# A change to a kernel

A Trainium2 kernel in raw Bass. Each change is traced through the code before it is run; then its result is given, and at the end why.

## The inputs

From the reference program:

~~~python
D_MODEL = 1024
BATCH = 1
SEQ = 256
DEPTH = 1
D_MIX = D_MODEL
RWKV_WIDTH = D_MIX // 2
RWKV_HEAD_DIM = 64
RWKV_HEADS = RWKV_WIDTH // RWKV_HEAD_DIM
DECAY_LORA = 64
ICLR_LORA = 64
GATE_LORA = 128
GLA_V_WIDTH = D_MIX - RWKV_WIDTH
GLA_HEADS = 4
GLA_DV = GLA_V_WIDTH // GLA_HEADS
GLA_DK = GLA_DV // 2
GLA_K_WIDTH = GLA_HEADS * GLA_DK
GLA_GATE_LORA = 16
GLA_TAU = 16.0
GLA_CHUNK = 16
N_GROUPS = 4
EXPERTS_PER_GROUP = 8
N_EXPERTS = N_GROUPS * EXPERTS_PER_GROUP
TOP_K = 2
D_EXPERT = 512
MOE_BLOCK = 128
RMS_EPS = 1e-6
RWKV_GN_EPS = 64e-5
RWKV_SPLITS = (RWKV_WIDTH, RWKV_WIDTH, RWKV_WIDTH, DECAY_LORA, DECAY_LORA, ICLR_LORA, ICLR_LORA, GATE_LORA)
GLA_SPLITS = (GLA_K_WIDTH, GLA_K_WIDTH, GLA_V_WIDTH, GLA_GATE_LORA, GLA_GATE_LORA, GLA_V_WIDTH)
RWKV_COLS = sum(RWKV_SPLITS)
D_IN_PROJ = RWKV_COLS + sum(GLA_SPLITS)
DEPTH_2 = 2
N_EVEN = (DEPTH_2 + 1) // 2
N_ODD = DEPTH_2 // 2
Q_BLOCK = 128
EPS = 1e-6
SB_HEADS = 8
SB_HEAD_DIM = 64
MLA_HEADS = 8
def setup_inputs(seed=0):
    out = dict(first_inputs(seed))
    for name, value in second_inputs(seed + 1).items():
        if name != "x":
            out[name + "_2"] = value
    return out
def setup_inputs(seed=0):
    import zlib
    import numpy as np
    out = dict(_drawn_inputs(seed))
    spreads = {}
    factors = {'rw_ln_b': 4.122,
     'moe_b_coarse': 3.5,
     'moe_b_fine': 3.016,
     'att_q_latent_norm_2': 5.425,
     'att_kv_latent_norm_2': 3.754,
     'att_q_norm_2': 3.385,
     'att_k_norm_2': 4.162,
     'ssm_norm_2': 42.958,
     'ssm_a_re_2': 200.0,
     'dffn_norm_2': 5.68,
     'moe_norm_2': 4.348,
     'ssm_a_im_2': 2.9,
     'ssm_log_dt_2': 2.913,
     'ssm_b_re_2': 2.863,
     'ssm_b_im_2': 3.255,
     'ssm_c_re_2': 2.995,
     'ssm_c_im_2': 2.827}
    for name, (base, spread) in spreads.items():
        noise = np.random.default_rng([zlib.crc32(name.encode()), seed]).standard_normal(out[name].shape)
        drawn = base * np.exp(spread * noise) if base else spread * noise
        out[name] = jnp.asarray(drawn.astype(out[name].dtype))
    for name, factor in factors.items():
        out[name] = (out[name] * factor).astype(out[name].dtype)
    return out
~~~

## The kernel

This version passes the check below. Parts that the changes do not touch are left out, as marked.

~~~python
from contextlib import ExitStack
import numpy as np
import concourse.bass as bass
from concourse import mybir
F32 = mybir.dt.float32
ALU = mybir.AluOpType
ACT = mybir.ActivationFunctionType
AXX = mybir.AxisListType.X
P = 128
T = 256
TT = T // P
D = 1024
KT = D // P
CH = 64
NCH = T // CH
HD = 64
NH = 8
HP = NH // 2
NLEV = 6
DIRS = 2
W = NH * HD
EXPM = float(np.exp(np.float32(-0.5)))
EPS = 1e-6
GN_EPS = 64e-5
RW_COLS = 1920
GL_Q = RW_COLS
GL_V = GL_Q + 512
GL_GATE = GL_V + 512
GL_OG = GL_GATE + 32
AT_V = 1024
AT_CQ = 1536
AT_KR = AT_CQ + 256 + 128
MR, MN, MQK = 32, 64, 96
N_E1, F1 = 32, 512
N_E2, F2 = 8, 3584
FC = 512
NFC = F2 // FC
CAP = P
HALF = CAP // 2
PAR = {}
# ... lines 41 to 46 left out
NPAR = _n
ROW = {}
# ... lines 49 to 53 left out
NROW = _n
def constants():
# ... lines 56 to 71 left out
    k["reset"] = np.concatenate([np.tile(t % CH != 0, (P, 1)), np.tile(t % CH != CH - 1, (P, 1))], 1)
    k["iota"] = np.tile(np.arange(CAP), (P, 1))
# ... lines 74 to 84 left out
CONST_COLS = {n: a.shape[1] for n, a in constants().items()}
# ... lines 86 to 90 left out
NCONST = _n
class Ring:
    def __init__(self, banks, filled, emptied, stages):
        self.banks, self.filled, self.emptied = banks, filled, emptied
        self.at, n = {}, 0
        for name, count in stages:
            self.at[name] = n
            n += count
        self.total = n
    def bank(self, n):
        return self.banks[n % 4]
    def claim(self, pe, n):
        if n >= 4:
            pe.wait_ge(self.emptied, n - 3)
        return self.banks[n % 4]
    def take(self, eng, n):
        eng.wait_ge(self.filled, n + 1)
        return self.banks[n % 4]
    def landed(self, eng, n):
        eng.wait_ge(self.emptied, n + 1)
class Own:
    def __init__(self, eng, sem):
        self.eng, self.sem, self.n = eng, sem, 0
    def __call__(self, ins):
        ins.then_inc(self.sem, 1)
        self.n += 1
        return self.n
    def settle(self):
        if self.n:
            self.eng.wait_ge(self.sem, self.n)
def block_kernel(nc, a, out):
    ctx = ExitStack()
    with ctx:
        def sb(name, shape, dt=F32, stack=None):
            return (stack or ctx).enter_context(nc.sbuf_tensor(name, shape, dt))
        def sem(name):
            return ctx.enter_context(nc.semaphore(name))
# ... lines 128 to 135 left out
        def pcol(name, i=0, n=1):
            o = PAR[name][0] + i
            return par[:, o:o + n]
        def row(name):
            o, n = ROW[name]
            return rows[:, o:o + n]
        def cst(name, i=0, n=None):
            o, m = C0[name]
            n = m if n is None else n
            return con[:, o + i * n:o + i * n + n]
        ident = cst("ident")
        psum = [ctx.enter_context(nc.psum_tensor(f"ps{i}", [P, 512], F32)) for i in range(8)]
# ... lines 148 to 183 left out
        AR = sb("AR", [P, 4, TT, 2, P], stack=rw)
        BK = sb("BK", [P, 2, 4, T], stack=rw)
        BKh = sb("BKh", [P, 2, 4, T], stack=rw)
        BKt = sb("BKt", [P, 2, W], stack=rw)
        AM = sb("AM", [P, NH, P], stack=rw)
        LN = sb("LN", [P, NH, 2, P], stack=rw)
        MQ = sb("MQ", [P, NH, 2, P], stack=rw)
        L1 = sb("L1", [P, NH, P], stack=rw)
        X = sca[:, 0, :].rearrange("p (h c) -> p h c", h=NH)
        XT = sca[:, 1, :].rearrange("p (h c) -> p h c", h=NH)
        WM = sca[:, 2, :].rearrange("p (h c) -> p h c", h=NH)
        TAM = L1
        Rf = sb("Rf", [P, TT, 4, P], stack=rw)
        GT = sb("GT", [P, NCH, 4, HD], stack=rw)
        Hc = sb("Hc", [P, NCH, 4, HD], stack=rw)
        S = sb("S", [P, NCH, 4, HD], stack=rw)
# ... lines 200 to 249 left out
        over = sb("over", [P, 1], mybir.dt.int32, stack=ffn)
        sel = sb("sel", [P, 2, TT, CAP], stack=ffn)
        selT = sb("selT", [CAP, T], stack=ffn)
        xgT = sb("xgT", [P, 2, KT, CAP], stack=ffn)
        sgx = sb("sgx", [CAP, FC], stack=ffn)
        hsb = sb("hsb", [CAP, FC], stack=ffn)
        hTs = sb("hTs", [P, 4, CAP], stack=ffn)
        yacc = sb("yacc", [CAP, D], stack=ffn)
        ffn.close()
# ... lines 259 to 298 left out
        route_known = sem("route_known")
        gu_read = sem("gu_read")
        down_read = sem("down_read")
        s5_arg = sem("s5_arg")
        s5_val = sem("s5_val")
        s5_mat = sem("s5_mat")
        s5_h = sem("s5_h")
        y_sum = sem("y_sum")
        y_gelu = sem("y_gelu")
        glu_sig = sem("glu_sig")
        out_ready = sem("out_ready")
        out_done = sem("out_done")
        inv_items = 4 + 4 + 2 + (NLEV - 1) * 2 + (NLEV - 2) * 2 + (NLEV - 1) * 2 + 4
        V = Ring(psum[0:4], v_filled, v_emptied, [
            ("ln1", 4), ("gl_z", 2)]
            + [(f"gl{d}_{n}", c) for d in range(DIRS) for n, c in (("q", 2), ("h", 2), ("y", 2))]
            + [("rw_p", 8), ("kk", 2)]
            + [(f"rw{d}_{n}", c) for d in range(DIRS) for n, c in (("t0", inv_items), ("t1", inv_items), ("s", 2), ("y", 2))]
            + [("bonus", 1), ("gate", 2), ("mixT", 4), ("wout", 4), ("ln2", 4), ("route1", 1), ("rank1", 1),
               ("att", 4), ("lat", 2), ("q_up", 4), ("kv_up", 4), ("heads", 3 * NH), ("wout2", 4),
               ("dffn", 4), ("ffn", 4 * NFC), ("ssm", 4), ("u", 2), ("s5", 24), ("glu", 4),
               ("moe", 4), ("route2", 1), ("rank2", 1)])
        S_ = Ring(psum[4:8], s_filled, s_emptied, [
            ("gl_qk", 2), ("gl_v", 2), ("gl_g", 1), ("gl_og", 2), ("gl0_kt", 1), ("gl1_kt", 1),
            ("vt", 2)]
            + [(f"rw{d}_{n}", c) for d in range(DIRS) for n, c in (("lora", 4), ("t0", 8), ("t1", 8))]
            + [("lat", 2), ("sqk", 4), ("sv", 2), ("headsT", 8)]
            + [("pair", 4 * HP)]
            + [("ffn", 4 * NFC), ("glu", 4)])
        class Experts:
            def __init__(self, name, count, nfc, used, last_s, twos=None):
                self.name, self.count, self.nfc, self.used, self.last_s = name, count, nfc, used, last_s
                self.twos = twos
                self.pair = name == "twos"
                self.hid_filled, self.hid_emptied = sem(name + "_hid_filled"), sem(name + "_hid_emptied")
                self.out_filled, self.out_emptied = sem(name + "_out_filled"), sem(name + "_out_emptied")
                self.dense_silu = sem(name + "_dense_silu")
                self.x_filled, self.x_emptied = sem(name + "_x_filled"), sem(name + "_x_emptied")
                self.y_filled, self.y_emptied = sem(name + "_y_filled"), sem(name + "_y_emptied")
                self.z_filled, self.z_emptied = sem(name + "_z_filled"), sem(name + "_z_emptied")
                self.silu, self.sel_ready = sem(name + "_silu"), sem(name + "_sel_ready")
                self.sel_weighted = sem(name + "_sel_weighted")
                full = self.items(False, False)
                self.len = len(full)
                self.first_len = self.len - 1
                self.back = {n: i - self.len for i, n in enumerate(full)}
            def items(self, first, last):
                out = []
                for c in range(self.nfc):
                    out += [f"gate{c}"] + [f"hT{c}"] * (not (first and c == 0)) + [f"up{c}"]
                    if c == self.nfc - 1 and not last:
                        out += ["ga", "gb"]
                    if c == min(1, self.nfc - 1):
                        out += ["selT"]
                return out
            def walk(self, eng, expert):
                expert(0, 0, 2, True, False)
                base = 2 + self.first_len
                with eng.Fori(0, self.count // 2 - 1) as i:
                    expert(i, 1, base + 2 * self.len * i, False, False)
                    expert(i, 2, base + 2 * self.len * i + self.len, False, False)
                i = self.count // 2 - 1
                expert(i, 1, base + 2 * self.len * i, False, True)
                return base + 2 * self.len * i + self.len - 2
            def phase(self, k, first):
                return 2 if first else (2 + self.first_len + (self.len if k == 2 else 0)) % 4
        loads, uses = {}, [0] * 6
        def use(name, i):
            uses[i] += 1
            loads[name] = (i, uses[i])
        for n, i in (("g0", 0), ("g1", 1), ("g2", 2), ("g3", 0), ("r0", 1), ("r1", 2), ("r2", 0), ("r3", 1),
                     ("o0", 2), ("o1", 0)):
            use(n, i)
        moe1_use = list(uses)
        uses = [u + N_E1 // 2 for u in uses]
        for n, i in (("a3", 0), ("a0", 1), ("a1", 2), ("a2", 3), ("p0", 4), ("p1", 5)):
            use(n, i)
        ffn_use = list(uses)
        for u in range(NFC):
            for j in range(3):
                use(f"f{u}_{j}", 3 * (u % 2) + j)
        for n, i in (("s0", 3), ("s1", 4), ("s2", 5)):
            use(n, i)
        moe2_use = list(uses)
        moe1_twos = Experts("twos", N_E1 // 2, 1, moe1_use, S_.at["rw1_t1"] + 7)
        moe1 = Experts("moe1", N_E1, 1, moe1_use, S_.at["rw1_t1"] + 7, moe1_twos)
        moe2 = Experts("moe2", N_E2, NFC, moe2_use, S_.at["glu"] + 3)
# ... lines 386 to 398 left out
        def scores_item(kind, h):
            return V.at["heads"] + 3 * h + ("stick", "latent", "sums").index(kind)
        def pair_item(kind, hp):
            return S_.at["pair"] + 4 * hp + ("turned0", "turned1", "stick", "latent").index(kind)
        def s5_item(kind, i):
            return V.at["s5"] + (2 * i + max(i - 1, 0) if kind == "in" else (23 if i == 7 else 3 * i + 4))
        def arrived(eng, name):
            i, n = loads[name]
            eng.wait_ge(slot_in[i], 16 * n)
            return slot[i]
        win = a["w_in"][0].rearrange("(t p) n -> p t n", p=P)
        ROOTS = ["ln1", "gla", "kk", "gn", "ln2", "lnf", "att", "lat", "heads", "dffn", "ssm", "moe"]
        NORMS = ["ln1", "ln2", "att", "dffn", "ssm", "moe"]
        block = ctx.enter_context(nc.Block())
        @block.sync
        def _(sp):
            def load(name, src, ring=None, item=None):
                if isinstance(ring, Ring):
                    sp.wait_ge(ring.filled, item + 1)
                elif ring is not None:
                    sp.wait_ge(ring, item)
                i, n = loads[name]
                sp.dma_start(slot[i][:, 0:src.shape[1], 0:src.shape[2]], src).then_inc(slot_in[i], 16)
# ... lines 422 to 441 left out
            def unit(parity, gate, up, down, vwait, swait):
                s = 3 * parity
                if vwait is not None:
                    sp.wait_ge(gu_read, vwait)
                sp.dma_start(slot[s][:], gate.rearrange("(t p) n -> p t n", p=P)).then_inc(slot_in[s], 16)
                sp.dma_start(slot[s + 1][:], up.rearrange("(t p) n -> p t n", p=P)).then_inc(slot_in[s + 1], 16)
                if swait is not None:
                    sp.wait_ge(down_read, swait)
                sp.dma_start(slot[s + 2][:].rearrange("p a b -> p (a b)").rearrange("p (t n) -> p t n", t=4),
                             down.rearrange("(t p) n -> p t n", p=P)).then_inc(slot_in[s + 2], 16)
# ... lines 452 to 455 left out
            def pair_of_units(experts_, free):
                for part in range(3):
                    if free is not None and part != 1:
                        sp.wait_ge(down_read if part else gu_read, free)
                    for m, e in enumerate(experts_):
                        w = (g1, u1, d1)[part][bass.ds(e, 1), :, :].rearrange("o k n -> (o k) n") \
                            if free is not None else (g1, u1, d1)[part][e]
                        o = slot[3 * m + part]
                        if part == 2:
# ... lines 465 to 471 left out
            aw = a["att_w_in_2"][0].rearrange("(t p) n -> p t n", p=P)
            load("a3", aw[:, :, 1536:1952], gu_read, N_E1)
            load("a0", aw[:, :, 0:512])
            load("a1", aw[:, :, 512:1024], down_read, N_E1)
# ... lines 476 to 483 left out
            for u in range(NFC):
# ... lines 485 to 495 left out
                unit(u % 2, fg[:, c], fu[:, c], fd[c, :], vw, sw)
            load("s0", a["ssm_w_in_2"][0].rearrange("(t p) n -> p t n", p=P), gu_read, N_E1 + NFC - 1)
            glu = a["ssm_w_glu_2"][0].rearrange("(t p) n -> p t n", p=P)
            for n, k in (("s1", 0), ("s2", 1)):
# ... lines 500 to 521 left out
        def _(pe):
            def mm(o, l, r, start=True, stop=True):
                return nc.tensor.matmul(o, l, r, start=start, stop=stop)
            def turn(n):
                for j in range(4):
                    b = V.claim(pe, n + j)
                    for k in range(2):
                        for t in range(TT):
                            c = (2 * j + k) * P
                            last = nc.tensor.transpose(b[:, k * T + t * P:k * T + t * P + P],
                                                       xn[:, t, c:c + P], ident)
                    last.then_inc(V.filled, 1)
            def project_T(o, w, c, width=P):
                for k in range(KT):
                    last = mm(o, w[:, k, c:c + width], hT[:, k, :], k == 0, k == KT - 1)
                return last
            def project(o, w, t, c, n):
                for k in range(KT):
                    last = mm(o, hT[:, k, t * P:t * P + P], w[:, k, c:c + n], k == 0, k == KT - 1)
                return last
# ... lines 542 to 777 left out
            pe.wait_ge(mixed, 2)
            turn(V.at["mixT"])
            V.landed(pe, V.at["mixT"] + 3)
            def out_proj(names, n):
                for c, name in enumerate(names):
                    w = arrived(pe, name)
                    for t in range(TT):
                        project(V.claim(pe, n + 2 * c + t)[:, :], w, t, 0, 512).then_inc(V.filled, 1)
            out_proj(("o0", "o1"), V.at["wout"])
            def expert(parity, loaded, hid, out_, vn, sn):
                vf, ve, vp = hid
                sf, se, sp_ = out_
                gate, up, down = slot[3 * parity:3 * parity + 3]
                down = down[:].rearrange("p a b -> p (a b)").rearrange("p (t n) -> p t n", t=4)
                pe.wait_ge(slot_in[3 * parity], 16 * loaded[0])
                pe.wait_ge(slot_in[3 * parity + 1], 16 * loaded[1])
                for f in range(4):
                    pe.wait_ge(ve, vn + f - 3)
                    b = V.bank(vp + f)
                    project_T(b[:, 0:T], gate, f * P)
                    project_T(b[:, T:2 * T], up, f * P).then_inc(vf, 1)
                pe.wait_ge(slot_in[3 * parity + 2], 16 * loaded[2])
                pe.wait_ge(ve, vn + 4)
                for t in range(TT):
                    for c in range(2):
                        pe.wait_ge(se, sn + 2 * t + c - 3)
                        b = S_.bank(sp_ + 2 * t + c)
                        for f in range(4):
                            last = mm(b[:, :], hact[:, parity, f, t * P:t * P + P],
                                      down[:, f, c * 512:c * 512 + 512], f == 0, f == 3)
                        last.then_inc(sf, 1)
            def dense(x):
                with pe.Fori(0, x.count * x.nfc // 2) as i:
                    for s in range(2):
                        k = [x.used[3 * s + j] + i + 1 for j in range(3)]
                        expert(s, k, (x.hid_filled, x.hid_emptied, 0), (x.out_filled, x.out_emptied, 0),
                               8 * i + 4 * s + 4, 8 * i + 4 * s + 4)
            def gathered(x):
                columns = [(m, slice(m * HALF, m * HALF + HALF)) for m in range(2)] if x.pair else [(0, slice(0, CAP))]
                def hidden(bank, b, half, parity, arrived_):
                    js = (half, 3 + half) if x.pair else (3 * parity + half,)
                    for j, count in zip(js, arrived_):
                        pe.wait_ge(slot_in[j], 16 * count)
                    for q in range(KT):
                        for m, c_ in columns:
                            last = mm(psum[bank % 4][c_, :], xgT[:, b, q, c_], slot[js[m]][:, q, :], q == 0, q == KT - 1)
                    last.then_inc(x.x_filled, 1)
                def gather(n, b, bank):
                    for j in range(2):
                        if n is not None:
                            pe.wait_ge(x.x_emptied, n + j - 3)
                        o = psum[(bank + j) % 4]
                        for k in range(4):
                            c = (4 * j + k) * P
                            for t in range(TT):
                                last = mm(o[:, k * CAP:k * CAP + CAP], xn[:, t, c:c + P], sel[:, b, t, :],
                                          t == 0, t == 1)
                        last.then_inc(x.x_filled, 1)
                def turn_hidden(n, bank, up_item):
                    pe.wait_ge(x.x_emptied, up_item + 1)
                    o = psum[bank % 4]
                    for f in range(4):
                        last = nc.tensor.transpose(o[:, f * CAP:f * CAP + CAP], hsb[:, f * P:f * P + P], ident)
                    last.then_inc(x.x_filled, 1)
                def down_proj(n, c, parity, arrived_, before):
                    js = (2, 5) if x.pair else (3 * parity + 2,)
                    w = [slot[j][:].rearrange("p a b -> p (a b)").rearrange("p (t n) -> p t n", t=4) for j in js]
                    for j, count in zip(js, arrived_):
                        pe.wait_ge(slot_in[j], 16 * count)
                    pe.wait_ge(x.x_emptied, n + 1)
                    if c == 0 and before is not None:
                        pe.wait_ge(x.y_emptied, 2 * before + 2)
                    for h in range(2):
                        for f in range(4):
                            for m, c_ in columns:
                                last = mm(psum[4 + h][c_, :], hTs[:, f, c_], w[m][:, f, h * 512:h * 512 + 512],
                                          c == 0 and f == 0, c == x.nfc - 1 and f == 3)
                        if c == x.nfc - 1:
                            last.then_inc(x.y_filled, 1)
                def scatter(e):
                    pe.wait_ge(x.y_emptied, 2 * e + 4)
                    for j in range(4):
                        pe.wait_ge(x.z_emptied, 4 * e + j + 1)
                        t, c = j // 2, j % 2
                        mm(psum[6 + j % 2][:, :], selT[:, t * P:t * P + P],
                           yacc[:, c * 512:c * 512 + 512]).then_inc(x.z_filled, 1)
                def loaded(i, k, c, j):
                    if x.pair:
                        return [x.used[3 * m + j] + 2 * i + k + 1 for m in range(2)]
                    u = k * x.nfc + c
                    return [x.used[3 * (u % 2) + j] + x.nfc * i + u // 2 + 1]
                def one(i, k, base, first, last):
                    at = {n: j for j, n in enumerate(x.items(first, last))}
                    ph = x.phase(k, first)
                    b = k % 2
                    e = 2 * i + k
                    for c in range(x.nfc):
                        par = (k * x.nfc + c) % 2
                        n = base + at[f"gate{c}"]
                        if c == 0:
                            pe.wait_ge(x.x_emptied, 2 if first else base + x.back["gb"] + 1)
                        if not (first and c == 0):
                            pe.wait_ge(x.x_emptied, n - 3)
                        hidden(ph + at[f"gate{c}"], b, 0, par, loaded(i, k, c, 0))
                        if f"hT{c}" in at:
                            n = base + at[f"hT{c}"]
                            pe.wait_ge(x.x_emptied, n - 3)
                            turn_hidden(n, ph + at[f"hT{c}"],
                                        base + (at[f"up{c - 1}"] if c else x.back[f"up{x.nfc - 1}"]))
                        n = base + at[f"up{c}"]
                        if not (first and c == 0):
                            pe.wait_ge(x.x_emptied, n - 3)
                        hidden(ph + at[f"up{c}"], b, 1, par, loaded(i, k, c, 1))
                        if f"hT{c}" in at:
                            ki, cc = (k, c - 1) if c else (k - 1, x.nfc - 1)
                            down_proj(base + at[f"hT{c}"], cc, 1 - par,
                                      loaded(i, ki, cc, 2), (e if c else e - 1) if not first else None)
                        if c == x.nfc - 1 and not last:
                            pe.wait_ge(x.sel_ready, e + 2)
                            gather(base + at["ga"], 1 - b, ph + at["ga"])
                        if c == min(1, x.nfc - 1):
                            if not first:
                                scatter(e - 1)
                            pe.wait_ge(x.x_emptied, base + at["selT"] - 3)
                            if x.pair:
                                pe.wait_ge(x.sel_weighted, e + 1)
                            o = psum[(ph + at["selT"]) % 4]
                            for t in range(TT):
                                r = nc.tensor.transpose(o[:, t * P:t * P + P], sel[:, b, t, :], ident)
                            r.then_inc(x.x_filled, 1)
                pe.wait_ge(x.sel_ready, 1)
                gather(None, 0, 0)
                n = x.walk(pe, one)
                pe.wait_ge(x.x_emptied, n - 3)
                up_item = n - len(x.items(False, True)) + x.items(False, True).index(f"up{x.nfc - 1}")
                turn_hidden(n, x.phase(1, False) + len(x.items(False, True)), up_item)
                i = x.count // 2 - 1
                down_proj(n, x.nfc - 1, (x.nfc + x.nfc - 1) % 2, loaded(i, 1, x.nfc - 1, 2), x.count - 1)
                scatter(x.count - 1)
            def experts(x, rank_item):
                pe.wait_ge(ranked, 1 if x is moe1 else 2)
                b = V.claim(pe, rank_item)
                n = x.count
                mm(b[:, 0:n], cst("before"), msk[:, 0, 0:n])
                mm(b[:, n:2 * n], cst("before"), msk[:, 1, 0:n], True, False)
                mm(b[:, n:2 * n], cst("ones"), msk[:, 0, 0:n], False, True)
                mm(b[:, 2 * n:3 * n], cst("ones"), msk[:, 0, 0:n], True, False)
                mm(b[:, 2 * n:3 * n], cst("ones"), msk[:, 1, 0:n], False, True).then_inc(V.filled, 1)
                V.landed(pe, rank_item)
                S_.landed(pe, x.last_s)
                either(pe, x, dense, gathered)
            pe.wait_ge(normed, 2)
            turn(V.at["ln2"])
            V.landed(pe, V.at["ln2"] + 3)
            pe.wait_ge(router_in, 16)
            b = V.claim(pe, V.at["route1"])
            for t in range(TT):
                last = project(b[:, t * 36:t * 36 + 36], wr, t, 0, 36)
            last.then_inc(V.filled, 1)
            experts(moe1, V.at["rank1"])
            pe.wait_ge(normed, 3)
            turn(V.at["att"])
            V.landed(pe, V.at["att"] + 3)
            w = arrived(pe, "a3")
            for t in range(TT):
                project(S_.claim(pe, S_.at["lat"] + t)[:, 0:416], w, t, 0, 416).then_inc(S_.filled, 1)
            for i in range(2):
                w = arrived(pe, f"a{i}")
                for j in range(2):
                    b = S_.claim(pe, S_.at["sqk"] + 2 * i + j)
                    for k in range(2):
                        last = project_T(b[:, k * T:k * T + T], w, (2 * j + k) * P)
                    last.then_inc(S_.filled, 1)
            pe.wait_ge(lat_ready, 1)
            for j in range(2):
                b = V.claim(pe, V.at["lat"] + j)
                for k in range(2 - j):
                    for t in range(TT):
                        c = (2 * j + k) * P
                        last = nc.tensor.transpose(b[:, k * T + t * P:k * T + t * P + P], lat[:, t, c:c + P], ident)
                last.then_inc(V.filled, 1)
            V.landed(pe, V.at["lat"] + 1)
# ... lines 960 to 974 left out
            pe.wait_ge(heads_ready, 1)
            for i, src in enumerate((qh, kh)):
                for j in range(4):
                    b = S_.claim(pe, S_.at["headsT"] + 4 * i + j)
                    for k in range(2):
                        for t in range(TT):
                            last = nc.tensor.transpose(b[0:MQK, k * T + t * P:k * T + t * P + P],
                                                       src[:, t, 2 * j + k, :], ident)
                    last.then_inc(S_.filled, 1)
            def scores(h):
                o, hp = 64 * (h % 2), h // 2
                b = V.claim(pe, scores_item("stick", h))
                mm(b[:, 0:T], sqkT[o:o + 64, 4 + hp, 0:P], sqkT[o:o + 64, hp, :])
                mm(b[:, T:T + P], sqkT[o:o + 64, 4 + hp, P:T], sqkT[o:o + 64, hp, P:T]).then_inc(V.filled, 1)
                b = V.claim(pe, scores_item("latent", h))
                mm(b[:, 0:P], qhT[:, h, 0:P], khT[:, h, 0:P])
                mm(b[:, P:3 * P], qhT[:, h, P:T], khT[:, h, :]).then_inc(V.filled, 1)
            S_.landed(pe, S_.at["headsT"] + 7)
            scores(0)
            for h in range(NH):
# ... lines 995 to 997 left out
                mm(b[:, 0:P], cst("after"), lf[:, 0:P])
                mm(b[:, P:T], cst("after"), lf[:, P:T], True, False)
                mm(b[:, P:T], cst("ones"), lf[:, T:T + P], False, True)
                mm(b[:, T:T + P], cst("after"), lf[:, T:T + P]).then_inc(V.filled, 1)
                if h + 1 < NH:
# ... lines 1003 to 1005 left out
                for k in range(3):
                    last = nc.tensor.transpose(b[:, k * P:k * P + P], mp[:, k * P:k * P + P], ident)
                last.then_inc(S_.filled, 1)
                if h % 2 == 0:
                    pair = S_.claim(pe, pair_item("stick", hp))
                pe.wait_ge(w_ready, h + 1)
                mm(pair[o:o + 64, 0:T], sV[:, 0, h * 64:h * 64 + 64], wT[:, 0:T], True, False)
                last = mm(pair[o:o + 64, P:T], sV[:, 1, h * 64:h * 64 + 64], wT[:, T:T + P], False, True)
                if h % 2 == 0:
                    last.then_inc(w_read, 1)
# ... lines 1016 to 1019 left out
                for k in range(2):
                    o = 64 * k
                    src = pTt[:, k, :]
                    mm(b[o:o + 64, 0:T], mV[:, 0, h - 1 + k, :], src[:, 0:T], True, False)
                    last = mm(b[o:o + 64, P:T], mV[:, 1, h - 1 + k, :], src[:, T:T + P], False, True)
                last.then_inc(S_.filled, 1)
            S_.landed(pe, pair_item("latent", HP - 1))
            out_proj(("p0", "p1"), V.at["wout2"])
            pe.wait_ge(normed, 4)
            turn(V.at["dffn"])
            V.landed(pe, V.at["dffn"] + 3)
            for u in range(NFC):
# ... lines 1032 to 1034 left out
            pe.wait_ge(normed, 5)
            turn(V.at["ssm"])
            V.landed(pe, V.at["ssm"] + 3)
            w = arrived(pe, "s0")
# ... lines 1039 to 1045 left out
            def s5_in(i):
                for m in range(2):
                    j = 2 * i + m
                    o = 32 * (j % 4)
                    b = V.claim(pe, s5_item("in", i) + m)
                    for k in range(2):
                        last = mm(b[:, k * T:k * T + T], bT[o:o + 32, j // 4, k, :], uT[o:o + 32, j // 4, :])
                    last.then_inc(V.filled, 1)
# ... lines 1054 to 1056 left out
            for i in range(8):
                pe.wait_ge(s5_h, i + 1)
                b = V.claim(pe, s5_item("out", i))
                for m in range(2):
                    j = 2 * i + m
                    o = 32 * (j % 4)
                    mm(b[o:o + 32, 0:T], cT[:, j, 0, :], hst[:, m, 0, :], True, False)
                    last = mm(b[o:o + 32, 0:T], cT[:, j, 1, :], hst[:, m, 1, :], False, True)
                last.then_inc(V.filled, 1)
# ... lines 1066 to 1090 left out
        def _(act):
            own = Own(act, act_own)
            def f(o, i, func, bias=0.0, scale=1.0, **k):
                return nc.scalar.activation(o, i, func, bias=bias, scale=scale, **k)
            def root(name, o, i):
                act.wait_ge(meansq, ROOTS.index(name) + 1)
                f(o, i, ACT.Sqrt).then_inc(rooted, 1)
            def empty(n, *moves):
                b = S_.take(act, n)
                for o, pick, scale in moves:
                    last = f(o, pick(b), ACT.Copy, scale=scale)
                last.then_inc(S_.emptied, 1)
# ... lines 1103 to 1167 left out
            root("gn", st[:, 64:80], st[:, 48:64])
            def gates(phase, n, credit, filled, emptied, done):
                for h in range(4):
                    act.wait_ge(filled, n + h + 1)
                    act.wait_ge(emptied, n + h - 1 + credit)
                    b = V.bank(phase + h)
                    f(sg[:, h % 2, :], b[:, 0:T], ACT.Silu).then_inc(done, 1)
            def dense(x):
                with act.Fori(0, x.count * x.nfc) as i:
                    gates(0, 4 * i, 4, x.hid_filled, x.hid_emptied, x.dense_silu)
            def gathered(x):
                def one(i, k, base, first, last):
                    at = {n: j for j, n in enumerate(x.items(first, last))}
                    ph = x.phase(k, first)
                    for c in range(x.nfc):
                        act.wait_ge(x.x_filled, base + at[f"gate{c}"] + 1)
                        if not (first and c == 0):
                            up = at[f"up{c - 1}"] if c else x.back[f"up{x.nfc - 1}"]
                            act.wait_ge(x.x_emptied, base + up + 1)
                        f(sgx[:, :], psum[(ph + at[f"gate{c}"]) % 4][:, :], ACT.Silu).then_inc(x.silu, 1)
                x.walk(act, one)
            root("ln2", st[:, 4:6], st[:, 2:4])
# ... lines 1190 to 1210 left out
            def soft(h):
                act.wait_ge(z_ready, h + 1)
                own(f(za[:, 1, :], za[:, 0, :], ACT.Abs))
                own.settle()
                own(f(za[:, 1, :], za[:, 1, :], ACT.Exp, scale=-1.0))
                own.settle()
                f(za[:, 1, :], za[:, 1, :], ACT.Ln, bias=1.0).then_inc(z_soft, 1)
            def probabilities(h):
                act.wait_ge(maxed, h + 1)
                for q, c in enumerate((slice(0, P), slice(P, 3 * P))):
                    last = f(mp[:, c], mz[:, c], ACT.Exp, bias=st[:, 24 + q:25 + q], scale=MQK ** -0.5,
                             accum_out=st[:, 26 + q:27 + q])
                last.then_inc(p_exp, 1)
# ... lines 1224 to 1264 left out
        def _(dve):
            own = Own(dve, dve_own)
            vec = nc.vector
            def tt(o, x, y, op):
                return vec.tensor_tensor(o, x, y, op)
            def ts(o, x, s1, op0, s2=None, op1=None):
                return vec.tensor_scalar(o, x, s1, s2, op0, op1) if op1 is not None else \
                    vec.tensor_scalar(o, x, s1, None, op0)
            def stt_(o, x, s, y, op0, op1):
                return vec.scalar_tensor_tensor(out=o, in0=x, scalar=s, in1=y, op0=op0, op1=op1)
            def do(ins):
                own(ins)
                own.settle()
            def signal(ins, s, value):
                ins.then_inc(s, 1)
                dve.wait_ge(s, value)
            def flat(x):
                return x.rearrange("p a b -> p (a b)")
            def spread(col, n):
                return col.unsqueeze(2).to_broadcast([col.shape[0], col.shape[1], n])
            def tiled(x, n):
                return x.unsqueeze(1).to_broadcast([x.shape[0], n, x.shape[1]])
            def rooted_(name):
                dve.wait_ge(rooted, ROOTS.index(name) + 1)
            def mean_square(name, i, o, n, eps):
                signal(ts(o, i, 1.0 / n, ALU.mult, eps, ALU.add), meansq, ROOTS.index(name) + 1)
# ... lines 1291 to 1306 left out
            def turned(n, gain=None):
                for j in range(4):
                    b = V.take(dve, n + j)
                    for k in range(2):
                        c = 2 * j + k
                        if gain:
                            last = ts(hT[:, c, :], b[:, k * T:k * T + T], pcol(gain, c), ALU.mult)
                        else:
                            last = vec.tensor_copy(hT[:, c, :], b[:, k * T:k * T + T])
                    last.then_inc(V.emptied, 1)
            def add_out(n):
                for c in range(2):
                    for t in range(TT):
                        b = V.take(dve, n + 2 * c + t)
                        o = x_sb[:, t, c * 512:c * 512 + 512]
                        tt(o, b[:, :], o, ALU.add).then_inc(V.emptied, 1)
                V.landed(dve, n + 3)
# ... lines 1324 to 1574 left out
            def top_two(k, n, t, group):
                do(ts(wexp[:, t, 0:n], wexp[:, t, 0:n], st[:, 20 + t:21 + t], ALU.mult))
                do(stt_(wexp[:, t, 0:n], lm[:, t, 0:n], top[:, t, 1:2], wexp[:, t, 0:n], ALU.is_ge, ALU.mult))
# ... lines 1578 to 1594 left out
            for t in range(TT):
                top_two(0, 32, t, True)
            def unit(hid, out_, n, sn, credit, silus, parity, weight):
                vf, ve, vp, done = hid
                sf, se, sp_ = out_
                for f in range(4):
                    dve.wait_ge(vf, n + f + 1)
                    dve.wait_ge(done, silus + f + 1)
                    b = V.bank(vp + f)
                    tt(hact[:, parity, f, :], b[:, T:2 * T], sg[:, f % 2, :], ALU.mult).then_inc(ve, 1)
                dve.sem_inc(gu_read, 1)
                dve.wait_ge(se, sn + credit)
                for t in range(TT):
                    for c in range(2):
                        dve.wait_ge(sf, sn + 2 * t + c + 1)
                        b = S_.bank(sp_ + 2 * t + c)
                        o = x_sb[:, t, c * 512:c * 512 + 512]
                        stt_(o, b[:, :], weight(t), o, ALU.mult, ALU.add).then_inc(se, 1)
                dve.sem_inc(down_read, 1)
            def dense(x):
                dve.sem_inc(x.hid_emptied, 4)
                dve.sem_inc(x.out_emptied, 4)
                with dve.Fori(0, x.count * x.nfc // 2) as i:
                    for s in range(2):
                        u = 2 * i + s
                        e = u // x.nfc if x.nfc > 1 else u
                        unit((x.hid_filled, x.hid_emptied, 0, x.dense_silu), (x.out_filled, x.out_emptied, 0),
                             4 * u, 4 * u, 4, 4 * u, s, lambda t: wexp[:, t, bass.ds(e, 1)])
                dve.wait_ge(x.out_emptied, 4 + 4 * x.count * x.nfc)
            def gathered(x):
                gain = "moe" if x is moe2 else "ln2"
                each = 2 if x.pair else 1
                def choose(e, b):
                    for t in range(TT):
                        for m in range(each):
                            n_ = CAP // each
                            ins = ts(sel[:, b, t, m * n_:m * n_ + n_], cst("iota")[:, 0:n_],
                                     rank[:, t, bass.ds(each * e + m, 1)], ALU.is_equal)
                    ins.then_inc(x.sel_ready, 1)
                def weigh(e, b):
                    dve.wait_ge(x.sel_ready, e + 1)
                    for t in range(TT):
                        for m in range(2):
                            o = sel[:, b, t, m * HALF:m * HALF + HALF]
                            ins = ts(o, o, wexp[:, t, bass.ds(2 * e + m, 1)], ALU.mult)
                    ins.then_inc(x.sel_weighted, 1)
                def take(n):
                    dve.wait_ge(x.x_filled, n + 1)
                def places(n, bank, b):
                    for j in range(2):
                        take(n + j)
                        for k in range(4):
                            c = 4 * j + k
                            ins = ts(xgT[:, b, c, :], psum[(bank + j) % 4][:, k * CAP:k * CAP + CAP], pcol(gain, c),
                                     ALU.mult)
                        ins.then_inc(x.x_emptied, 1)
                def outputs(e):
                    for h in range(2):
                        dve.wait_ge(x.y_filled, 2 * e + h + 1)
                        vec.tensor_copy(yacc[:, h * 512:h * 512 + 512], psum[4 + h][:, :]).then_inc(x.y_emptied, 1)
                    dve.sem_inc(down_read, 2 if x.pair else min(2, x.nfc))
                def add(e):
                    dve.wait_ge(x.z_emptied, 4 * e + 2)
                    for j in range(4):
                        t, c = j // 2, j % 2
                        dve.wait_ge(x.z_filled, 4 * e + j + 1)
                        o = x_sb[:, t, c * 512:c * 512 + 512]
                        if x.pair:
                            ins = tt(o, psum[6 + j % 2][:, :], o, ALU.add)
                        else:
                            ins = stt_(o, psum[6 + j % 2][:, :], wexp[:, t, bass.ds(e, 1)], o, ALU.mult, ALU.add)
                        ins.then_inc(x.z_emptied, 1)
                def one(i, k, base, first, last):
                    at = {n: j for j, n in enumerate(x.items(first, last))}
                    ph = x.phase(k, first)
                    b = k % 2
                    e = 2 * i + k
                    if x.pair:
                        weigh(e, b)
                    if not last:
                        choose(e + 1, 1 - b)
                    for c in range(x.nfc):
                        dve.wait_ge(x.silu, x.nfc * e + c + 1)
                        dve.sem_inc(x.x_emptied, 1)
                        if f"hT{c}" in at:
                            take(base + at[f"hT{c}"])
                            vec.tensor_copy(hTs[:, :, :].rearrange("p a b -> p (a b)"),
                                            psum[(ph + at[f"hT{c}"]) % 4][:, :]).then_inc(x.x_emptied, 1)
                            if c >= 2:
                                dve.sem_inc(down_read, 1)
                        take(base + at[f"up{c}"])
                        tt(hsb[:, :], psum[(ph + at[f"up{c}"]) % 4][:, :], sgx[:, :], ALU.mult).then_inc(x.x_emptied, 1)
                        dve.sem_inc(gu_read, each)
                        if c == 0 and not first:
                            outputs(e - 1)
                        if c == x.nfc - 1 and not last:
                            places(base + at["ga"], ph + at["ga"], 1 - b)
                        if c == min(1, x.nfc - 1):
                            if not first:
                                add(e - 1)
                            take(base + at["selT"])
                            vec.tensor_copy(selT[:, :], psum[(ph + at["selT"]) % 4][:, 0:T]).then_inc(x.x_emptied, 1)
                dve.sem_inc(x.y_emptied, 2)
                dve.sem_inc(x.z_emptied, 2)
                choose(0, 0)
                places(0, 0, 0)
                n = x.walk(dve, one)
                take(n)
                vec.tensor_copy(hTs[:, :, :].rearrange("p a b -> p (a b)"),
                                psum[(x.phase(1, False) + len(x.items(False, True))) % 4][:, :]).then_inc(x.x_emptied, 1)
                outputs(x.count - 1)
                add(x.count - 1)
                dve.wait_ge(x.z_emptied, 4 * x.count + 2)
            def ranks(k, x, item):
                n = x.count
                own.settle()
                for t in range(TT):
                    do(ts(msk[:, t, 0:n], lm[:, t, 0:n], top[:, t, 1:2], ALU.is_ge))
                signal(vec.memset(st[:, 92:93], 0.0), ranked, k)
                b = V.take(dve, item)
                own(vec.tensor_reduce(cnt[:, 0:1], b[:, 2 * n:3 * n], AXX, ALU.max))
                stt_(rank[:, :, 0:n], b[:, 0:2 * n].rearrange("p (t e) -> p t e", t=TT), 1.0, msk[:, :, 0:n],
                     ALU.add, ALU.mult).then_inc(V.emptied, 1)
                V.landed(dve, item)
                own.settle()
                do(ts(rank[:, :, 0:n], rank[:, :, 0:n], -1.0, ALU.add))
                do(ts(cnt[:, 1:2], cnt[:, 0:1], HALF + 0.5, ALU.is_ge))
                signal(stt_(over[:, :], cnt[:, 0:1], CAP + 0.5, cnt[:, 1:2], ALU.is_ge, ALU.add), route_known, k)
            ranks(1, moe1, V.at["rank1"])
            either(dve, moe1, dense, gathered)
            norm("lnf", x_sb)
            signal(tt(x_sb[:, :, :], x_sb[:, :, :], tiled(row("lnf"), TT), ALU.mult), mixed, 3)
            norm("att")
            turned(V.at["att"], "att")
            S_.landed(dve, S_.at["lat"] + 1)
            for t in range(TT):
                for i, (lo, n) in enumerate(((0, 256), (256, 128))):
                    own(vec.tensor_tensor_reduce(out=sqr[:, lo:lo + n], in0=lat[:, t, lo:lo + n],
                                                 in1=lat[:, t, lo:lo + n], scale=1.0 / n, scalar=0.0, op0=ALU.mult,
                                                 op1=ALU.add, accum_out=st[:, 8 + 2 * t + i:9 + 2 * t + i]))
                own.settle()
            mean_square("lat", st[:, 8:12], st[:, 16:20], 1, EPS)
            rooted_("lat")
            do(vec.reciprocal(st[:, 20:24], st[:, 20:24]))
            for t in range(TT):
                for i, (lo, n) in enumerate(((0, 256), (256, 128))):
                    x = lat[:, t, lo:lo + n]
                    do(ts(x, x, st[:, 20 + 2 * t + i:21 + 2 * t + i], ALU.mult))
# ... lines 1743 to 1765 left out
            sqh = sqr[:, :].rearrange("p (h c) -> p h c", h=NH)
            for i, x in enumerate((qh, kh)):
                for t in range(TT):
                    do(tt(sqh, x[:, t], x[:, t], ALU.mult))
# ... lines 1770 to 1775 left out
            rpv = [rp[:, i, :].rearrange("p (h c) -> p h c", h=NH) for i in range(3)]
            for i, x in enumerate((qh, kh)):
                for t in range(TT):
                    do(tt(x[:, t], x[:, t], spread(stt[:, 2 * i + t, :], MQK), ALU.mult))
# ... lines 1780 to 1791 left out
            def edge(x):
                return x.rearrange("p (a b) -> p a b", a=3)[:, 0::2, :]
            def stick_scores(h):
                b = V.take(dve, scores_item("stick", h))
                vec.tensor_copy(za[:, 0, :], b[:, 0:3 * P]).then_inc(V.emptied, 1)
                V.landed(dve, scores_item("stick", h))
                signal(vec.memset(st[:, 91:92], 0.0), z_ready, h + 1)
            def latent_max(h):
                b = V.take(dve, scores_item("latent", h))
                own(tt(edge(mz), edge(b[:, 0:3 * P]), tiled(cst("causal"), 2), ALU.add))
                own.settle()
                vec.tensor_copy(mz[:, P:2 * P], b[:, P:2 * P]).then_inc(V.emptied, 1)
                V.landed(dve, scores_item("latent", h))
                own(vec.tensor_reduce(st[:, 22:23], mz[:, 0:P], AXX, ALU.max))
                do(vec.tensor_reduce(st[:, 23:24], mz[:, P:3 * P], AXX, ALU.max))
                if h:
                    dve.wait_ge(S_.filled, pair_item(f"turned{(h - 1) % 2}", (h - 1) // 2) + 1)
                signal(ts(st[:, 24:26], st[:, 22:24], -(MQK ** -0.5), ALU.mult), maxed, h + 1)
# ... lines 1810 to 1815 left out
                signal(tt(edge(lf), edge(lf), tiled(cst("before"), 2), ALU.mult), fails, h + 1)
# ... lines 1817 to 1834 left out
                signal(tt(edge(wT), edge(wT), tiled(cst("before"), 2), ALU.mult), w_ready, h + 1)
# ... lines 1836 to 1888 left out
            def s5_table(n, j0, jn):
                c, s = spread(q(14)[:, j0:j0 + jn], n), spread(q(15)[:, j0:j0 + jn], n)
                re, mi = rot[:, 0, j0:j0 + jn, 0:n], rot[:, 1, j0:j0 + jn, 0:n]
                ra, rb = rot[:, 0, j0:j0 + jn, n:2 * n], rot[:, 1, j0:j0 + jn, n:2 * n]
                ta, tb = rtm[:, 0, :, 0:n], rtm[:, 1, :, 0:n]
                own(tt(ta, mi, s, ALU.mult))
                own(tt(tb, mi, c, ALU.mult))
                own(tt(ra, re, c, ALU.mult))
                own(tt(rb, re, s, ALU.mult))
                own.settle()
                own(tt(ra, ra, ta, ALU.subtract))
                do(tt(rb, rb, tb, ALU.add))
# ... lines 1901 to 1992 left out
_RAW = ["x", "w_in", "rw_g2", "w_out", "moe_w_gate", "moe_w_up", "moe_w_down", "att_w_in_2", "att_w_q_up_2",
# ... lines 1994 to 2026 left out
def kernel(**inputs):
# ... lines 2028 to 2033 left out
    for name, v in given.items():
        arrays[f"in_{name}"] = v = np.ascontiguousarray(v)
        aps[name] = nc.dram_tensor(f"in_{name}", v.shape, mybir.dt.from_np(v.dtype), kind="ExternalInput").ap()
    out = nc.dram_tensor("out", (1, T, D), F32, kind="ExternalOutput").ap()
# ... lines 2038 to 2041 left out
~~~

## The check

Each version is built for the chip and then run in the instruction-level simulator with its race detector on. The run must end, and the outputs must be finite and agree with the reference within bounds. A version can fail by a data race, a semaphore race, a deadlock, NaN or inf, wrong values, a read of memory that it has not written, or a refusal by the build. The simulator fills memory that was never written with NaN and refuses most reads of bytes that still belong to an earlier tile.

## Change 1, to the kernel above

~~~diff
--- before.py
+++ after.py
@@ -340,9 +340,11 @@
                 self.sel_weighted = sem(name + "_sel_weighted")
                 full = self.items(False, False)
                 self.len = len(full)
-                self.first_len = self.len - 1
+                self.first_len = len(self.items(True, False))
                 self.back = {n: i - self.len for i, n in enumerate(full)}
             def items(self, first, last):
+                if self.pair:
+                    return ["gate0", "up0"] + ["ga", "gb"] * (not last) + ["hT0", "selT"]
                 out = []
                 for c in range(self.nfc):
                     out += [f"gate{c}"] + [f"hT{c}"] * (not (first and c == 0)) + [f"up{c}"]
@@ -899,14 +901,41 @@
                             if not first:
                                 scatter(e - 1)
                             pe.wait_ge(x.x_emptied, base + at["selT"] - 3)
-                            if x.pair:
-                                pe.wait_ge(x.sel_weighted, e + 1)
                             o = psum[(ph + at["selT"]) % 4]
                             for t in range(TT):
                                 r = nc.tensor.transpose(o[:, t * P:t * P + P], sel[:, b, t, :], ident)
                             r.then_inc(x.x_filled, 1)
+                def one_pair(i, k, base, first, last):
+                    at = {n: j for j, n in enumerate(x.items(first, last))}
+                    ph, b, e = x.phase(k, first), k % 2, 2 * i + k
+                    pe.wait_ge(x.x_emptied, 2 if first else base + x.back["gb"] + 1)
+                    if not first:
+                        pe.wait_ge(x.x_emptied, base + at["gate0"] - 3)
+                    hidden(ph + at["gate0"], b, 0, 0, loaded(i, k, 0, 0))
+                    if not first:
+                        pe.wait_ge(x.x_emptied, base)
+                        scatter(e - 1)
+                        pe.wait_ge(x.x_emptied, base + at["up0"] - 3)
+                    hidden(ph + at["up0"], b, 1, 0, loaded(i, k, 0, 1))
+                    if not last:
+                        pe.wait_ge(x.sel_ready, e + 2)
+                        gather(base + at["ga"], 1 - b, ph + at["ga"])
+                    n = base + at["hT0"]
+                    pe.wait_ge(x.x_emptied, n - 3)
+                    turn_hidden(n, ph + at["hT0"], base + at["up0"])
+                    down_proj(n, 0, 0, loaded(i, k, 0, 2), None if first else e)
+                    pe.wait_ge(x.x_emptied, base + at["selT"] - 3)
+                    pe.wait_ge(x.sel_weighted, e + 1)
+                    o = psum[(ph + at["selT"]) % 4]
+                    for t in range(TT):
+                        r = nc.tensor.transpose(o[:, t * P:t * P + P], sel[:, b, t, :], ident)
+                    r.then_inc(x.x_filled, 1)
                 pe.wait_ge(x.sel_ready, 1)
                 gather(None, 0, 0)
+                if x.pair:
+                    pe.wait_ge(x.x_emptied, x.walk(pe, one_pair))
+                    scatter(x.count - 1)
+                    return
                 n = x.walk(pe, one)
                 pe.wait_ge(x.x_emptied, n - 3)
                 up_item = n - len(x.items(False, True)) + x.items(False, True).index(f"up{x.nfc - 1}")
@@ -1669,8 +1698,6 @@
                     ph = x.phase(k, first)
                     b = k % 2
                     e = 2 * i + k
-                    if x.pair:
-                        weigh(e, b)
                     if not last:
                         choose(e + 1, 1 - b)
                     for c in range(x.nfc):
@@ -1694,10 +1721,38 @@
                                 add(e - 1)
                             take(base + at["selT"])
                             vec.tensor_copy(selT[:, :], psum[(ph + at["selT"]) % 4][:, 0:T]).then_inc(x.x_emptied, 1)
+                def turn(n, bank):
+                    take(n)
+                    vec.tensor_copy(hTs[:, :, :].rearrange("p a b -> p (a b)"),
+                                    psum[bank % 4][:, :]).then_inc(x.x_emptied, 1)
+                def one_pair(i, k, base, first, last):
+                    at = {n: j for j, n in enumerate(x.items(first, last))}
+                    ph, b, e = x.phase(k, first), k % 2, 2 * i + k
+                    weigh(e, b)
+                    if not last:
+                        choose(e + 1, 1 - b)
+                    dve.wait_ge(x.silu, e + 1)
+                    dve.sem_inc(x.x_emptied, 1)
+                    if not first:
+                        add(e - 1)
+                    take(base + at["up0"])
+                    tt(hsb[:, :], psum[(ph + at["up0"]) % 4][:, :], sgx[:, :], ALU.mult).then_inc(x.x_emptied, 1)
+                    dve.sem_inc(gu_read, 2)
+                    if not last:
+                        places(base + at["ga"], ph + at["ga"], 1 - b)
+                    turn(base + at["hT0"], ph + at["hT0"])
+                    outputs(e)
+                    take(base + at["selT"])
+                    vec.tensor_copy(selT[:, :], psum[(ph + at["selT"]) % 4][:, 0:T]).then_inc(x.x_emptied, 1)
                 dve.sem_inc(x.y_emptied, 2)
                 dve.sem_inc(x.z_emptied, 2)
                 choose(0, 0)
                 places(0, 0, 0)
+                if x.pair:
+                    x.walk(dve, one_pair)
+                    add(x.count - 1)
+                    dve.wait_ge(x.z_emptied, 4 * x.count + 2)
+                    return
                 n = x.walk(dve, one)
                 take(n)
                 vec.tensor_copy(hTs[:, :, :].rearrange("p a b -> p (a b)"),
~~~

### Trace

1. The diff, hunk by hunk.
   - `Experts`: `first_len` is now the length of `items(True, False)`, and the pair form gets its own item list, so `back`, bases and phases change.
   - PE: `one` loses the `sel_weighted` wait. The new `one_pair` touches PSUM banks 0-7, `x_filled`, `x_emptied`, `sel_weighted`, `y_*` and `z_*`. The pair gets its own ending.
   - DVE: `one` loses `weigh`. New `turn` and `one_pair` touch `hTs`, `hsb`, `selT`, `yacc`, `xgT`, `sel`, `gu_read` and `down_read`. The pair gets its own ending.

2. Do the lists still agree with `walk`?
   - For the pair, a full list is gate0, up0, ga, gb, hT0, selT: `len` = 6, `first_len` = 6. `back` is gate0 -6, up0 -5, gb -3, selT -1.
   - The last list is gate0, up0, hT0, selT, four items. With `count` 16, the first base is 2, k=1 has 8+12i, k=2 has 14+12i, and the last has 92.
   - `walk` returns 8+84+6-2 = 96, the exact item total.
   - For the other forms, `items(True, False)` drops only hT0, so `first_len` is still `len - 1`.

3. Do phases match bases modulo four? First: 2 and 2. k=1: (2+6)%4 = 0 and 8+12i gives 0. k=2: 14%4 = 2 and 14+12i gives 2. Every item n therefore lands in bank n%4.

4. Are banks free when written? Item n needs `x_emptied` at n-3.
   - First trip: items 2 and 3 use untouched banks 2 and 3. Items 4 and 5 wait for 1 and 2, item 6 for 3, item 7 for 4.
   - Middle trip, base 8: gate0 waits for 6 and 5, up0 for 6, ga/gb for 7 and 8, hT0 for 9, selT for 10.
   - Last trip, base 92: hT0 is 94 and waits for 91; selT is 95 and waits for 92.
   The increments on DVE come in the order gate0, up0, ga, gb, hT0, selT, which is the list order, and PE fills in that order too. Each bank is covered.

5. ScalarE still runs the old `one`. With `nfc` = 1 it waits for `x_filled` at base+1, then for `x_emptied` at base+`back["up0"]`+1 = base-4, which is the previous up0. Thus `sgx` is overwritten only after the previous `hsb` product has read it. `silu` counts e+1 per trip, matching DVE's wait.

6. Is there a cycle of waits? For e=1, base 8:
   - PE issues gate0, waits for 8 (selT of pair 0), then `scatter(0)` needs `y_emptied` 4. DVE's `outputs(0)` made it 2+2, before copying selT, so both come.
   - `scatter` item j=2 needs `z_emptied` 3, which `add(0)` supplies. DVE reaches `add(0)` after `silu` 2, which depends only on the already issued gate0.
   - PE's up0 follows. `gather` needs `sel_ready` 3 from `choose(2)`, issued at the top of the DVE trip.
   - hT0 waits for up0's emptying; `down_proj` waits for hT0's copy and for `y_emptied` 2e+2 = 4, already reached. `outputs(1)` then takes `y_filled` 3 and 4.
   For the first pair, `before` is None and banks 4-5 are free. No cycle appears.

7. Weight slots: `loaded` asks for `used + 2*i + k + 1`, one fill per pair. `gu_read` rises by 2 after up0 is filled and `down_read` by 2 in `outputs(e)`. Down weights of e+1 can load after `outputs(e)`, and PE wants them only in `down_proj(e+1)`. Part of `pair_of_units` is left out; totals per pair do not change.

8. Buffers, writer against reader:
   - `hTs`: `turn(e)` follows `outputs(e-1)`, whose `y_filled` proves that `down_proj(e-1)` has read it.
   - `hsb`: rewritten after the previous hT0 was taken, so its transposes are done.
   - `yacc` and `selT`: `add(e-1)` waits for all four `z_filled` before `outputs(e)` and the selT copy write.
   - `xgT[1-b]`: written after up0(e), which follows both readers of pair e-1.
   - `sel`: `weigh(e)` follows `places(e)`, hence PE's gather. `choose(e+1)` follows the taking of selT(e-1), hence its transposes. The removed `sel_weighted` wait reappears before the transposes, at e+1.
   - PSUM banks 6-7 keep their `z_emptied` guards; `add` also still waits for 4e+2 before it rereads `x_sb`.
   No new shape, dtype or allocation arises.

9. The new `pe.wait_ge(x.x_emptied, base)` before `scatter(e-1)`: can another increment meet it? The intended one is the completion of the selT(e-1) copy, number base. The next is `dve.sem_inc(x.x_emptied, 1)` for gate0(e).
   - Between them DVE holds the four `weigh` and four `choose` instructions and the wait for `silu`. `silu(e)` needs gate0(e), which PE issues after only base-2. No semaphore chain from the copy's completion to this increment is printed.
   - The Trainium skill warns that sequencer-only increments can fire while earlier engine instructions are in flight. On that reading the count could reach base with the copy pending, and `scatter` would read `selT` too early.
   - Against that, the copy precedes eight vector instructions in a strict FIFO, while the increment needs a whole gate projection and a Silu, issued after the selT transposes. The intended order is thus comfortable in time. Both increments also come from one engine in program order; how this builder places `sem_inc` relative to pending work is not printed.
   - The old pair path met no such case: its first wait past the selT count was satisfied by the later hT0 copy. This stays open as a risk, not a shown failure.

10. The endings: PE waits for 96, when nothing further increments `x_emptied` for this form, so the last selT has landed; `scatter(15)` then needs `y_emptied` 34 = 2+32. DVE runs `add(15)` and waits for `z_emptied` 66 = 2+64. The early returns skip only the old deferred hT0 and down projection, which `one_pair` already did for every pair.

11. Weighing: counts, phases, buffers and waits agree on the first, middle and last trips. The riskiest new access is PE's read of `selT` in `scatter(e-1)`, closed by `pe.wait_ge(x.x_emptied, base)` provided that gate0's increment stays behind the copy's. Should the detector treat those two as unordered, a semaphore race would come first. The forecast is a pass with that reservation.

Verdict before the run: it passes the check (chance of passing: 62 in 100).

### Result

The version failed with a semaphore race.

~~~text
SemaphoreRace: DVE (I-8284) increments semaphore 166:twos_x_emptied from 8 to 9 and is not ordered after PE (I-10465)'s wait for it >= 8, which can be met by DVE (I-8214) (incremented it to 8) and also by this update: on hardware the wait may pass after either.
~~~

## Trying a fix

Step 9 found it. I-8214 is pair 0's `selT` copy (8), I-8284 pair 1's `dve.sem_inc(x.x_emptied, 1)` (9), and I-10465 the new `pe.wait_ge(x.x_emptied, base)`, base 8. The repair can order that increment behind the copy's completion: DVE can wait for `base` first.

~~~diff
--- before.py
+++ after.py
@@ -1733,4 +1733,5 @@
                         choose(e + 1, 1 - b)
                     dve.wait_ge(x.silu, e + 1)
+                    dve.wait_ge(x.x_emptied, base)
                     dve.sem_inc(x.x_emptied, 1)
                     if not first:
~~~

All `base` increments come from DVE before this wait, so it can always be met, and gate0's increment then follows everything that PE's wait counts. Counts do not move: 2 on the first trip, 8 + 12i and 14 + 12i inside, 92 last. The waits for `base` in `gather` and before the last `selT` are covered too. Other increments of this semaphore follow a wait or ride on vector instructions. What remains is a fault hidden in left-out slot loading. Chance of passing: 87 in 100.

The patched version passed the check.

The run confirms that `dve.wait_ge(x.x_emptied, base)` closes the race and that no further fault shows in the check; the patched version was not run on a chip. This cures the fault, since gate0's increment now follows every increment that PE's wait counts. PE's order of gate0 and `scatter` is kept. DVE gives up only the freedom to raise gate0's count before the `selT` copy has landed. The same line could also stand above the `silu` wait.

## Why change 1 failed

The rule that decides is that an increment which a wait for at least a count did not count is safe when it is ordered after that wait, or after the increments that the wait counted. Gate0's increment had neither order: PE issues gate0 before it waits for `base`, and gate0's fill is what releases `silu` and, through it, the increment. Before the change, `down_proj` waited for the hT0 copy, count `base + 2`, ahead of `scatter`.

Chip effect is not run. The Trainium skill's page on PSUM says that sequencer semaphore operations wait only for the dispatch of earlier engine work. If `sem_inc` is one, it could supply the eighth count while the selT copy is pending, and `scatter` would read `selT` before that copy has finished writing it. The copy stands ahead of eight queued vector instructions and has a gate projection's time, so harm is possible but not established.

The trace in hindsight. Step 9 found the exact pair of increments, wrote that no semaphore chain from the copy's completion to the increment is printed, and then let the case go: "The intended order is thus comfortable in time." Time orders nothing for a race detector. The missing chain was one of the two orders that would have sufficed, and the patched version supplies it. The other, from PE's wait to the increment, is ruled out by what step 9 itself notes, that PE issues gate0 after only `base` - 2: `hidden` for gate0 stands above `pe.wait_ge(x.x_emptied, base)`. Step 11 should then have forecast the semaphore race.

Step 9's remark on the old path holds. The bases, phases and bank counts in steps 2 to 4 and the totals in step 10 recount correctly.

To carry over. When a wait for at least a count is added, check that each increment of that semaphore which the wait does not count is ordered after the wait or after the increments that the wait counts; a long delay between the two updates does not order them.
